# A change to a kernel

A Trainium2 kernel in raw Bass for eight cores. Each change is traced through the code before it is run; then its result is given, and at the end why.

## The inputs

From the reference program:

~~~python
D_MODEL = 1024
BATCH = 32
SEQ = 256
DEPTH = 4
DEC_BATCH = 2
DEC_SEQ = 2048
PAST_LEN = 256
GRID_W = 64
N_HEADS = 8
HEAD_DIM = 64
ATTN_WIDTH = N_HEADS * HEAD_DIM
CONV_WIDTH = D_MODEL // 2
CONV_K = 3
D_FF = 4 * D_MODEL
WIN_R = 8
WIN_C = 16
Q_BLOCK = 128
IN_COLS = 3 * ATTN_WIDTH + 3 * CONV_WIDTH + 2 * D_MODEL
SPLIT_POINTS = (ATTN_WIDTH, 2 * ATTN_WIDTH, 3 * ATTN_WIDTH,
                3 * ATTN_WIDTH + CONV_WIDTH, 3 * ATTN_WIDTH + 2 * CONV_WIDTH,
                3 * ATTN_WIDTH + 3 * CONV_WIDTH, 3 * ATTN_WIDTH + 3 * CONV_WIDTH + D_MODEL)
SCALE = HEAD_DIM ** -0.5
ALPHA = (2.0 * DEPTH) ** 0.25
BETA = (8.0 * DEPTH) ** -0.25
LN_EPS = 1e-5
def setup_inputs(seed: int = 0) -> dict:
    key = jax.random.key(seed)
    ks = jax.random.split(key, 32)
    n = jax.random.normal
    f32 = jnp.float32
    d = D_MODEL
    return {
        'x_prompt': n(ks[0], (BATCH, SEQ, d), f32),
        'x_sample': n(ks[1], (DEC_BATCH, DEC_SEQ, d), f32),
        'cache_k': n(ks[2], (DEC_BATCH, DEPTH, N_HEADS, PAST_LEN, HEAD_DIM), f32),
        'cache_v': n(ks[3], (DEC_BATCH, DEPTH, N_HEADS, PAST_LEN, HEAD_DIM), f32),
        'c': n(ks[4], (DEC_BATCH, d), f32),
        'c_ctx': n(ks[5], (d,), f32),
        'w_mod': n(ks[6], (DEPTH, d, 6 * d), f32) * (0.5 * d ** -0.5),
        'b_mod': n(ks[7], (DEPTH, 6 * d), f32) * 0.01,
        'w_in': n(ks[8], (DEPTH, d, IN_COLS), f32) * d ** -0.5,
        'rpb': n(ks[9], (DEPTH, N_HEADS, 2 * WIN_R - 1, 2 * WIN_C - 1), f32) * 0.5,
        'conv_w': n(ks[10], (DEPTH, CONV_K, CONV_WIDTH), f32) * CONV_K ** -0.5,
        'conv_b': n(ks[11], (DEPTH, CONV_WIDTH), f32) * 0.01,
        'w_attn_proj': n(ks[12], (DEPTH, ATTN_WIDTH, d), f32) * ATTN_WIDTH ** -0.5,
        'w_conv_proj': n(ks[13], (DEPTH, CONV_WIDTH, d), f32) * CONV_WIDTH ** -0.5,
        'w_o': n(ks[14], (DEPTH, d, d), f32) * (BETA * d ** -0.5),
        'ln1_g': 1.0 + 0.01 * n(ks[15], (DEPTH, d), f32),
        'ln1_b': 0.01 * n(ks[16], (DEPTH, d), f32),
        'w1': n(ks[17], (DEPTH, d, D_FF), f32) * d ** -0.5,
        'b1': 0.01 * n(ks[18], (DEPTH, D_FF), f32),
        'w2': n(ks[19], (DEPTH, D_FF, d), f32) * (BETA * D_FF ** -0.5),
        'b2': 0.01 * n(ks[20], (DEPTH, d), f32),
        'ln2_g': 1.0 + 0.01 * n(ks[21], (DEPTH, d), f32),
        'ln2_b': 0.01 * n(ks[22], (DEPTH, d), f32),
    }
~~~

## The kernel

This version passes the check below. Parts that the changes do not touch are left out, as marked.

~~~python
import numpy as np
from contextlib import ExitStack
import concourse.bass as bass
import concourse.mybir as mybir
from concourse.bass_utils import run_bass_kernel_spmd
F32 = mybir.dt.float32
BF16 = mybir.dt.bfloat16
AF = mybir.ActivationFunctionType
ALU = mybir.AluOpType
D = 1024
DEPTH = 4
H = 8
# ... lines 13 to 25 left out
TN = (512, 512, 512, 256, 192)
# ... lines 27 to 34 left out
QBLK = 14
UNITS = ("A0", "A1", "A2", "A3", "A4", "A5", "U0", "U1", "U2", "U3", "G0", "G1", "G2", "G3", "G4", "G5", "G6", "B0", "B1", "M0", "M1", "M2")
UNITS_OF = {"k": ("A0", "A1"), "v": ("A4", "A2"), "q": ("A3", "A5"), "u": ("A0", "A1"), "cg": ("A4", "A2"),
# ... lines 38 to 47 stand in the diff
CO = {}
_at = 0
for _n, _w in (("bmod", 192), ("l1g", 32), ("l1b", 32), ("l2g", 32), ("l2b", 32), ("b1", 128), ("b2", 32), ("cw", 48),
# ... lines 51 to 54 left out
class Counts:
# ... lines 56 to 58 left out
    def sig(self, sem, *names, by=1):
        self.reached[sem] = self.reached.get(sem, 0) + by
        for n in names:
            self.events[n] = (sem, self.reached[sem])
        return self.sems[sem], by
    def at(self, *name):
        if self.table is None:
            return self.sems["pe_out"], 1
        sem, value = self.table[name]
        return self.sems[sem], value
class Ring:
    def __init__(self, n):
        self.n, self.order, self.place = n, [], {}
    def take(self, *name):
        self.place[name] = len(self.order)
        self.order.append(name)
    def slot(self, *name):
        return self.place[name] % self.n
    def before(self, *name):
        k = self.place[name] - self.n
        return self.order[k] if k >= 0 else None
class Places:
    def __init__(self):
        self.last, self.had, self.where = {}, {}, {}
        self.turn = 0
    def take(self, places, *name):
        self.where[name] = tuple(places)
        self.had[name] = [self.last[p] for p in places if p in self.last]
        for p in places:
            self.last[p] = name
# ... lines 89 to 97 left out
def tile_steps(l, t):
# ... lines 99 to 102 left out
        both = [([("x", 0, 0, n, 0), ("x", 1, 0, n, n)], [], 2 * n)]
        groups = ((0, 1, 2), (3, 4))
    else:
        both = [([("x", c, 0, n, 0)], [], n) for c in range(2)]
# ... lines 107 to 112 left out
    steps = []
# ... lines 114 to 131 left out
def beats(l):
    steps = []
    for hp in range(4):
        for t in full_tiles(l):
            ts = tile_steps(l, t)
            for n, (pieces, masks, cols) in enumerate(ts):
                steps.append((hp, t, pieces, masks, cols, n == 0, n == len(ts) - 1))
    groups = [(kind, cc, t) for kind in ("u", "cg") for t, _ in z_tiles(l) for cc in range(4)]
    mods = list(range(4, 12)) if l == 0 else []
    units = []
    for n, w in enumerate(groups):
        if n < 4 * len(mods) and n % 4 == 3:
            units += [("mod", 0, mods[n // 4], 0), ("mod", 0, mods[n // 4], 1)]
        units += [w + (0,), w + (1,)]
    share = [3 if b >= 2 and steps[b - 2][5] else 1 for b in range(len(steps))]
    total, upto, between = sum(share), 0, []
    for b in range(len(steps)):
        between.append(units[upto * len(units) // total:(upto + share[b]) * len(units) // total])
        upto += share[b]
# ... lines 151 to 156 stand in the diff
def plan():
    bank, unit = Places(), Places()
    R = {"p": Ring(NPB), "pt": Ring(NPT), "sc": Ring(NSC)}
    for g in range(4):
        for kh in range(2):
            unit.take((("G0", "G1", "G2", "G3", "G4", "G5", "G6", "U3")[2 * g + kh],), "mod", 0, g, kh)
        bank.rotate("mod", 0, g)
    def use(l, w):
        for kh, u in enumerate(UNITS_OF[w]):
            unit.take((u,), w, l, kh)
# ... lines 167 to 172 left out
    def kv(l, t, n, norm):
# ... lines 174 to 185 left out
    for l in range(DEPTH):
        tiles = full_tiles(l)
        last = tiles[-1]
# ... lines 189 to 195 left out
        for hp in range(4):
# ... lines 197 to 200 left out
        steps, between = beats(l)
# ... lines 202 to 225 left out
        for half in range(2):
# ... lines 227 to 236 left out
        for half in range(2):
# ... lines 238 to 249 left out
        def w1(g, t, norm=None):
            for fc in range(8):
                if norm is not None and fc == 4:
                    sums(l, 1, norm)
                    scratch(l, 1, norm)
                bank.rotate("w1", l, g, t, fc)
                R["pt"].take("w1", l, g, t, fc)
        items = mlp_items(l)
        for g in range(4):
            for n in range(4):
                unit.take((W1_UNITS[g % 2][n],), "w1", l, g, n)
            for n in range(4):
                unit.take((W2_UNITS[g % 2][n],), "w2", l, g, n)
        if l + 1 < DEPTH:
            use(l + 1, "k")
            use(l + 1, "v")
            use(l + 1, "q")
        def mod_half(k):
            m = mod_halves(l, k)
            if m:
                unit.take((MOD_UNITS[(2 * m[0] + m[1]) % 4],), "mod", l + 1, *m)
                if m[1] == 0:
                    bank.take((7,), "mod", l + 1, m[0])
        w1(*items[0], last)
        for k, (g, t) in enumerate(items):
            if k + 1 < len(items):
                w1(*items[k + 1])
            mod_half(2 * k)
            for oc in range(8):
                if g == 3 and t != tiles[0] and oc == 4:
                    sums(l, 2, tiles[tiles.index(t) - 1])
                    scratch(l, 2, tiles[tiles.index(t) - 1])
                bank.rotate("w2", l, g, t, oc)
            mod_half(2 * k + 1)
        if l + 1 == DEPTH:
            sums(l, 2, last)
            scratch(l, 2, last)
    return bank, unit, R
def emit(table):
    nc = bass.Bass("TRN2", target_bir_lowering=False)
    def din(name, shape, dt=F32):
        return nc.dram_tensor(name, list(shape), dt, kind="ExternalInput").ap()
    def dout(name, shape):
        return nc.dram_tensor(name, list(shape), F32, kind="ExternalOutput").ap()
# ... lines 294 to 332 left out
    SC = [SCR[:, 512 * i:512 * (i + 1)] for i in range(NSC)]
# ... lines 334 to 352 left out
    sig, at = C.sig, C.at
    bank, unit, R = plan()
    def ps(*name):
        b = bank.where[name][0]
        return PS[b // 2][:, (b % 2) * 512:(b % 2) * 512 + 512]
# ... lines 358 to 362 left out
    sc = lambda *n: SC[R["sc"].slot(*n)]
# ... lines 364 to 370 left out
    def vslot(chunk):
        return (chunk - 2) % 17
# ... lines 373 to 379 left out
    def like_z(ap, t):
        return ap.rearrange("p (s w) -> p s w", w=256) if t < 3 else ap
    def tensor_program(e):
# ... lines 383 to 388 stand in the diff
            nk = 4 * len(halves)
            for kc in range(nk) if part is None else range(4 * part, 4 * part + 4):
                w = wunit(*halves[kc // 4])[:, kc % 4, :]
                if chunks:
                    e.wait_ge(*at(*chunks, kc))
                mm = e.matmul(ps(*name)[:, 0:n], lhsT=lhs(w, kc), rhs=rhs(w, kc), start=(kc == 0), stop=(kc == nk - 1))
            return mm
        def loaded(*halves):
            for w in halves:
                e.wait_ge(*at("w", *w))
        def mod_half_group(l, g, half):
            if half == 0:
                for kh in range(2):
                    e.wait_ge(*at("w", "mod", l, g, kh))
                claim("mod", l, g)
            for fl in (2 * half, 2 * half + 1):
                for kc in range(8):
                    mm = e.matmul(ps("mod", l, g)[:, 2 * fl:2 * fl + 2],
                                  lhsT=wunit("mod", l, g, kc // 4)[:, kc % 4, fl * 128:(fl + 1) * 128], rhs=SCB[:, kc, :],
                                  start=(kc == 0), stop=(kc == 7))
            if half:
                mm.then_inc(*sig("pe_out", ("w_read", "mod", l, g, 0), ("w_read", "mod", l, g, 1), ("psg", "mod", l, g)))
        def kv(l, t, n, last, norm):
# ... lines 412 to 417 left out
            for i in range(4):
                mm = group(("k", l, t, i), n, wk, lambda w, kc: w[:, i * 128:(i + 1) * 128], lambda w, kc: HM[:, kc, tok(t, n)],
                           chunks=("h", l, t) if t < 4 and i == 0 else None)
                mm.then_inc(*sig("pe_out", ("psg", "k", l, t, i), *([("w_read",) + w for w in wk] if last and i == 3 else [])))
# ... lines 422 to 425 left out
            for i in range(n // 128):
                mm = group(("v", l, t, i), 512, wv, lambda w, kc: HM[:, kc, TS[t] + i * 128:TS[t] + (i + 1) * 128], lambda w, kc: w)
                mm.then_inc(*sig("pe_out", ("psg", "v", l, t, i),
                                 *([("w_read",) + w for w in wv] if last and i == n // 128 - 1 else [])))
        def q_group(l, hp, t, last):
# ... lines 431 to 434 left out
            mm.then_inc(*sig("pe_out", ("psg", "q", l, hp, t), *([("w_read",) + w for w in wq] if last else [])))
        def z_group(kind, l, cc, t, n, half, first, last):
            wz = [(kind, l, 0), (kind, l, 1)]
            if first:
                loaded(*wz)
            mm = group((kind, l, cc, t), n, wz, lambda w, kc: w[:, cc * 128:(cc + 1) * 128], lambda w, kc: HM[:, kc, tok(t, n)],
                       half)
            if half:
                mm.then_inc(*sig("pe_out", ("psg", kind, l, cc, t), *([("w_read",) + w for w in wz] if last else [])))
        def attention(l):
            steps, between = beats(l)
            tiles = full_tiles(l)
            zt = z_tiles(l)
            e.wait_ge(*at("kctx", l))
# ... lines 449 to 460 stand in the diff
                    claim("s", l, b)
                    if first:
                        e.wait_ge(*at("q", l, hp, t))
                    pair = PS[b % 2]
                    for src, idx, q0, q1, off in pieces:
                        for h in range(2):
                            lo, hi = 64 * h, 64 * h + 64
                            if src == "k":
                                lhs = KT[lo:hi, hp, idx * 128:(idx + 1) * 128]
                            else:
                                lhs = KCX[lo:hi, hp, idx * 128:(idx + 1) * 128]
# ... lines 472 to 478 stand in the diff
                    prob = PB[R["p"].slot(l, b - 2)]
                    if first:
                        claim("acc", l, hp, t, 0)
                        claim("acc", l, hp, t, 1)
                    for n, (src, idx, q0, q1, off) in enumerate(pieces):
                        begin, end = first and n == 0, last and n == len(pieces) - 1
                        for part in range(2):
                            for h in range(2):
# ... lines 487 to 492 left out
                                mm = e.matmul(ps("acc", l, hp, t, part)[64 * h:64 * h + 64, q0:q1], lhsT=lhs,
                                              rhs=prob[:, h, off:off + q1 - q0], start=begin, stop=end)
                        if end:
# ... lines 496 to 503 stand in the diff
                for half in range(2):
                    wg = [(f"{gn}{half}", l, 0), (f"{gn}{half}", l, 1)]
                    wp = [(f"{pn}{half}", l, 0)]
                    wb = [("bg", l, 0), ("bg", l, 1)]
                    for t in tiles:
                        n = TN[t]
                        end = t == tiles[-1]
                        for ol in range(4):
                            oc = half * 4 + ol
# ... lines 513 to 516 left out
                            mm.then_inc(*sig("pe_out", ("psg", gn, l, t, oc),
                                             *([("w_read",) + w for w in wg] if end and ol == 3 else [])))
                            if rnd == 0 and half == 1:
# ... lines 520 to 523 left out
                                mm.then_inc(*sig("pe_out", ("psg", "bg", l, t, ol),
# ... lines 525 to 531 left out
                            mm.then_inc(*sig("pe_out", ("psg", pn, l, t, oc), *([("proj", l, rnd)] if end and oc == 7 else []),
                                             *([("w_read",) + w for w in wp] if end and ol == 3 else [])))
        def wo(l, t, last, norm):
# ... lines 535 to 538 left out
            for oc in range(8):
# ... lines 540 to 543 left out
                mm.then_inc(*sig("pe_out", ("psg", "wo", l, t, oc), *([("wo", l, t)] if oc == 7 else []),
                                 *([("w_read",) + w for w in ww[0] + ww[1]] if last and oc == 7 else [])))
        def ln_sums(l, which, t):
# ... lines 547 to 554 left out
            mm.then_inc(*sig("pe_out", ("psg", "sum", l, which, t), ("psg", "sq", l, which, t)))
        def w1(l, g, t, last, norm=None):
            ww = [[("w1", l, g, ch * 2 + kh) for kh in range(2)] for ch in range(2)]
            if t == 0:
                loaded(*ww[0], *ww[1])
            for fc in range(8):
                if norm is not None and fc == 4:
                    ln_sums(l, 1, norm)
                mm = group(("w1", l, g, t, fc), TN[t], ww[fc // 4], lambda w, kc: w[:, (fc % 4) * 128:(fc % 4) * 128 + 128],
                           lambda w, kc: HM[:, kc, tok(t)], chunks=("h2", l, t) if g == 0 and fc == 0 else None)
                mm.then_inc(*sig("pe_out", ("psg", "w1", l, g, t, fc),
                                 *([("w_read",) + w for w in ww[0] + ww[1]] if last and fc == 7 else [])))
        def w2(l, g, t, k, last, norm):
# ... lines 568 to 571 left out
            for oc in range(8):
# ... lines 573 to 576 left out
                mm.then_inc(*sig("pe_out", ("psg", "w2", l, g, t, oc), *([("ff_read", l, k)] if oc == 7 else []),
                                 *([("w_read",) + w for w in ww[0] + ww[1]] if last and oc == 7 else [])))
        def mod_half(l, k):
            m = mod_halves(l, k)
            if m:
                mod_half_group(l + 1, *m)
        e.wait_ge(*at("cond"))
        e.wait_ge(*at("ones"))
        for g in range(4):
            mod_half_group(0, g, 0)
            mod_half_group(0, g, 1)
        for l in range(DEPTH):
            tiles = full_tiles(l)
            kvt = kv_tiles(l)
            for n, (t, nk) in enumerate(kvt):
                kv(l, t, nk, n == len(kvt) - 1, full_tiles(l - 1)[-1] if n == 0 and l else None)
            for hp in range(4):
                for t in tiles:
                    q_group(l, hp, t, hp == 3 and t == tiles[-1])
            attention(l)
            gates(l)
            for n, t in enumerate(tiles):
                wo(l, t, n == len(tiles) - 1, tiles[n - 1] if n else None)
            items = mlp_items(l)
            w1(l, 0, tiles[0], False, tiles[-1])
            for k, (g, t) in enumerate(items):
                if k + 1 < len(items):
                    w1(l, *items[k + 1], items[k + 1][1] == tiles[-1])
                mod_half(l, 2 * k)
                w2(l, g, t, k, t == tiles[-1], tiles[tiles.index(t) - 1] if g == 3 and t != tiles[0] else None)
                mod_half(l, 2 * k + 1)
        ln_sums(DEPTH - 1, 2, full_tiles(DEPTH - 1)[-1])
    def scalar_program(e):
        def staged(name, n):
            freed = R["sc"].before(*name)
            if freed:
                if freed[0] in "kv":
                    e.wait_ge(*at("stg_out", *freed))
                else:
                    e.wait_ge(*at("sc_read", *freed))
            e.activation(out=sc(*name)[:, 0:n], in_=ps(*name)[:, 0:n], func=AF.Identity).then_inc(
                *sig("act_out", ("stg",) + name))
# ... lines 619 to 632 stand in the diff
                e.wait_ge(*(at("spill", l - 1, x) if l else at("h", 0, x)))
            e.activation(out=V[:, vslot(TS[t] // 128 + i), :, :].rearrange("p h (s f) -> p h s f", s=3)[:, :, 0:3:2, :],
                         in_=ps(*name).rearrange("p (h s f) -> p h s f", h=4, s=2), func=AF.Identity).then_inc(
                *sig("act_out", ("psg_read",) + name, *([("v_in", l)] if last else [])))
        def load_em(l, hp, n):
            h, qt = n // 4, n % 4
            k = (l, hp * 2 + h, qt)
            e.wait_ge(*at("ms", *k))
            if n == 0 and hp <= 1:
                for x in ((0, 1), (3,))[hp]:
                    e.wait_ge(*(at("spill", l - 1, x) if l else at("h", 0, x)))
                if hp == 1 and l <= 1:
                    e.wait_ge(*at("h", l, 4))
            if n == 0 and hp >= 2:
                e.wait_ge(*at("em_read", l, hp - 2))
            e.activation(out=EM[hp % 2][:, h, qt * QBLK * 64:(qt + 1) * QBLK * 64], in_=MS[n % 2], func=AF.Exp).then_inc(
                *sig("act_out", ("ms_read",) + k, ("em", l, hp)))
        def attention(l):
            steps, between = beats(l)
# ... lines 652 to 661 stand in the diff
                    hp, t = steps[b - 3][0], steps[b - 3][1]
                    n = TN[t]
                    freed = R["sc"].before("rden", l, hp, t)
                    if freed[0] in "kv":
                        e.wait_ge(*at("stg_out", *freed))
                    else:
                        e.wait_ge(*at("sc_read", *freed))
                    rd = sc("rden", l, hp, t)
                    e.wait_ge(*at("psg", "acc", l, hp, t))
                    e.activation(out=rd[:, 0:n], in_=ps("acc", l, hp, t, 1)[:, 0:n], func=AF.Ln).then_inc(
# ... lines 672 to 675 left out
                if b < nb:
                    hp, t, pieces, masks, cols, first, last = steps[b]
                    freed = R["p"].before(l, b)
                    if freed:
                        e.wait_ge(*at("p_read", *freed))
                    e.wait_ge(*at("psg", "s", l, b))
                    pair = PS[b % 2][:, :].rearrange("p (e n) -> p e n", e=2)[:, :, 0:cols]
                    prob = PB[R["p"].slot(l, b)][:, :, 0:cols]
# ... lines 684 to 686 left out
                    elif not masks:
                        e.activation(out=prob, in_=pair, func=AF.Exp, scale=SCALE).then_inc(
                            *sig("act_out", ("e", l, b), ("p", l, b), ("psg_read", "s", l, b)))
# ... lines 690 to 696 stand in the diff
        def gates(l):
            tiles = full_tiles(l)
            for rnd, gn in enumerate(("ga", "gc")):
                for half in range(2):
                    for t in tiles:
                        for ol in range(4):
                            oc = half * 4 + ol
                            freed = R["pt"].before(gn, l, t, oc)
                            if freed:
                                e.wait_ge(*at("pt_read", *freed))
                            e.wait_ge(*at("psg", gn, l, t, oc))
                            e.activation(out=pt(gn, l, t, oc)[:, 0:TN[t]], in_=ps(gn, l, t, oc)[:, 0:TN[t]],
                                         func=AF.Sigmoid).then_inc(
                                *sig("act_out", (gn, l, t, oc), ("psg_read", gn, l, t, oc)))
        def ybys(l, which, t, c):
            n = TN[t]
            e.wait_ge(*at("x_sum", l, which, t, c))
            if which == 1 and c == 0:
                e.wait_ge(*at("wo", l, t))
            if which == 2 and c == 0 and t != 0:
                ts = full_tiles(l)
                e.wait_ge(*at("psg", "sq", l, 2, ts[ts.index(t) - 1]))
# ... lines 719 to 721 left out
        def rstd(l, which, t):
            n = TN[t]
            buf = sc("rstd", l, which, t)
            e.wait_ge(*at("var", l, which, t))
            e.activation(out=buf[:, 0:n], in_=buf[:, 0:n], func=AF.Ln, bias=EPSC[:, 0:1], scale=1.0).then_inc(
                *sig("act_out", ("var_ln", l, which, t)))
            e.wait_ge(*at("var_ln", l, which, t))
            e.activation(out=buf[:, 0:n], in_=buf[:, 0:n], func=AF.Exp, scale=-0.5).then_inc(
                *sig("act_out", ("rstd", l, which, t)))
        def modulated(l, which, t, c):
            k, names = (3, ("h2", l, t)) if which == 1 else (0, ("h", l + 1, t))
            if which == 2 and l + 1 == DEPTH:
                return
            e.wait_ge(*at("x_norm", l, which, t, c))
            e.activation(out=HM[:, c, tok(t)], in_=xt(t)[:, c, :], func=AF.Identity, bias=der(k + 1, t, c),
                         scale=der(k, t, c)).then_inc(*sig("act_out", names + (c,), names))
        def square(l, k, fc):
            g, t = mlp_items(l)[k]
            if fc == 0 and k >= 2:
                e.wait_ge(*at("ff_read", l, k - 2))
            e.wait_ge(*at("relu", l, g, t, fc))
            e.activation(out=HID[k % 2][:, fc, 0:TN[t]], in_=pt("w1", l, g, t, fc)[:, 0:TN[t]], func=AF.Square).then_inc(
                *sig("act_out", ("ff", l, g, t, fc), ("pt_read", "w1", l, g, t, fc)))
# ... lines 745 to 778 stand in the diff
            tiles = full_tiles(l)
            kvt = kv_tiles(l + 1) if l + 1 < DEPTH else ()
# ... lines 781 to 791 stand in the diff
        def kv_evict(l, n, c):
            kvt = kv_tiles(l)
            t, nk = kvt[n]
            end = n == len(kvt) - 1
            if c < 4:
                k_evict(l, t, c, nk, end and c == 3)
            elif c - 4 < nk // 128:
                v_evict(l, t, c - 4, end and c - 4 == nk // 128 - 1)
# ... lines 800 to 813 left out
    def vector_program(e):
        def mod_in(l, g):
            e.wait_ge(*at("psg", "mod", l, g))
            b0 = CO["bmod"] + l * 48 + g * 4
            e.tensor_tensor(out=MODV[:, l % 2, g * 4:g * 4 + 4, :], in0=ps("mod", l, g)[:, 0:8].rearrange("p (f k) -> p f k", k=2),
                            in1=CST[:, b0:b0 + 4].unsqueeze(2).to_broadcast([128, 4, 2]), op=ALU.add).then_inc(
                *sig("dve_out", ("modv", l, g), ("psg_read", "mod", l, g)))
# ... lines 821 to 826 left out
            e.tensor_scalar_mul(out=DER[:, 2, :, :], in0=modv(l, 2), scalar1=1.0 / ALPHA).then_inc(*sig("dve_out", ("g_mix", l)))
            e.tensor_scalar_mul(out=DER[:, 5, :, :], in0=modv(l, 5), scalar1=1.0 / ALPHA).then_inc(*sig("dve_out", ("g_ff", l)))
# ... lines 829 to 833 left out
            e.tensor_scalar_add(out=DER[:, 3, :, :], in0=modv(l, 4), scalar1=1.0).then_inc(*sig("dve_out", ("sc2", l)))
# ... lines 835 to 844 left out
            e.tensor_scalar_add(out=DER[:, 0, :, :], in0=modv(l, 1), scalar1=1.0).then_inc(*sig("dve_out", ("sc1", l)))
            e.wait_ge(*at("sc1", l))
            if l == 0:
                e.tensor_scalar_add(out=DER[:, 1, :, :], in0=modv(l, 0), scalar1=0.0).then_inc(*sig("dve_out", ("der_h", l)))
# ... lines 849 to 857 left out
        def attention(l):
            steps, between = beats(l)
            tiles = full_tiles(l)
            zt = z_tiles(l)
            nb = len(steps)
            def evict_between(units):
                for kind, cc, zt_, half in units:
# ... lines 865 to 867 left out
                    elif half:
# ... lines 869 to 871 left out
                        e.wait_ge(*at("psg", kind, l, cc, zt_))
# ... lines 873 to 879 left out
            for hp in range(1, 4, 2):
                for t in tiles:
                    e.wait_ge(*at("psg", "q", l, hp, t))
                    e.tensor_copy(out=QA[:, hp, tok(t)], in_=ps("q", l, hp, t)[:, 0:TN[t]]).then_inc(
                        *sig("dve_out", ("q", l, hp, t), ("psg_read", "q", l, hp, t)))
            for b in range(nb + 3):
                if b < nb:
                    evict_between(between[b])
                if b >= 3 and steps[b - 3][6]:
# ... lines 889 to 891 left out
                    e.tensor_tensor(out=QA[:, hp, tok(t)], in0=ps("acc", l, hp, t, 0)[:, 0:n],
                                    in1=sc("rden", l, hp, t)[:, 0:n], op=ALU.mult).then_inc(
# ... lines 894 to 896 left out
                hp, t, pieces, masks, cols, first, last = steps[b]
# ... lines 898 to 906 left out
        def halo(l):
# ... lines 908 to 911 left out
            e.tensor_tensor(out=zb[:, :, 1:7, 0], in0=zb[:, :, 0:6, 256], in1=fl(0, 6), op=ALU.mult).then_inc(*sig("dve_out"))
# ... lines 913 to 916 left out
                                op=ALU.mult).then_inc(*sig("dve_out"))
            else:
                e.memset(Z[:, :, EZ - 1:EZ], 0.0).then_inc(*sig("dve_out"))
# ... lines 920 to 925 stand in the diff
            freed = R["sc"].before("conv", l, t, cc)
            if freed[0] in "kv":
                e.wait_ge(*at("stg_out", *freed))
            s = like_z(sc("conv", l, t, cc)[:, 0:n], t)
# ... lines 930 to 937 left out
        def gates(l):
            tiles = full_tiles(l)
            for half in range(2):
                for t in tiles:
                    n = TN[t]
                    for ol in range(4):
                        oc = half * 4 + ol
                        if half == 1:
                            conv(l, t, ol)
                            e.wait_ge(*at("conv", l, t, ol))
                            e.wait_ge(*at("psg", "bg", l, t, ol))
                            e.tensor_tensor(out=zview(ol, t, 1), in0=like_z(ps("bg", l, t, ol)[:, 0:n], t),
                                            in1=like_z(sc("conv", l, t, ol)[:, 0:n], t), op=ALU.mult).then_inc(
                                *sig("dve_out", ("bgz", l, t, ol), ("psg_read", "bg", l, t, ol), ("sc_read", "conv", l, t, ol)))
                        e.wait_ge(*at("ga", l, t, oc))
                        e.wait_ge(*at("psg", "ap", l, t, oc))
# ... lines 954 to 956 left out
            for half in range(2):
                for t in tiles:
                    n = TN[t]
                    for ol in range(4):
                        oc = half * 4 + ol
                        freed = R["pt"].before("gconv", l, t, oc)
                        if freed:
                            e.wait_ge(*at("pt_read", *freed))
                        tmp = pt("gconv", l, t, oc)
                        e.wait_ge(*at("gc", l, t, oc))
                        e.wait_ge(*at("psg", "cp", l, t, oc))
# ... lines 968 to 973 left out
        def residual(l, which, name, t, oc, kind, after=None):
            if after:
                e.wait_ge(*at(*after))
            e.wait_ge(*at("psg", *name))
# ... lines 978 to 980 left out
        def ln_chain(l, which, t):
            n = TN[t]
            mean, var, sq = (sc(x, l, which, t)[:, 0:n] for x in ("mean", "rstd", "nmr"))
            for x in ("mean", "rstd", "nmr"):
                freed = R["sc"].before(x, l, which, t)
                if freed and freed[0] in "kv":
                    e.wait_ge(*at("stg_out", *freed))
            e.wait_ge(*at("psg", "sum", l, which, t))
            e.tensor_scalar_mul(out=mean, in0=ps("sum", l, which, t)[:, 0:n], scalar1=1.0 / D).then_inc(
                *sig("dve_out", ("mean", l, which, t), ("psg_read", "sum", l, which, t)))
            e.wait_ge(*at("mean", l, which, t))
            e.tensor_tensor(out=sq, in0=mean, in1=mean, op=ALU.mult).then_inc(*sig("dve_out", ("mean_sq", l, which, t)))
            e.wait_ge(*at("mean_sq", l, which, t))
            e.scalar_tensor_tensor(out=var, in0=ps("sq", l, which, t)[:, 0:n], scalar=1.0 / D, in1=sq, op0=ALU.mult,
                                   op1=ALU.subtract).then_inc(
                *sig("dve_out", ("var", l, which, t), ("psg_read", "sq", l, which, t)))
        def ln_shift(l, which, t):
            n = TN[t]
            mean, rs, nmr = (sc(x, l, which, t)[:, 0:n] for x in ("mean", "rstd", "nmr"))
            e.wait_ge(*at("rstd", l, which, t))
            e.scalar_tensor_tensor(out=nmr, in0=mean, scalar=-1.0, in1=rs, op0=ALU.mult, op1=ALU.mult).then_inc(
                *sig("dve_out", ("nmr", l, which, t), ("sc_read", "mean", l, which, t)))
        def ln_apply(l, which, t, c):
            n = TN[t]
            x = xt(t)[:, c, :]
            if c == 0:
                ln_shift(l, which, t)
            e.tensor_tensor(out=x, in0=x, in1=sc("rstd", l, which, t)[:, 0:n], op=ALU.mult).then_inc(
                *sig("dve_out", ("x_rstd", l, which, t, c), ("sc_read", "rstd", l, which, t)))
            e.wait_ge(*at("x_rstd", l, which, t, c))
            e.tensor_tensor(out=x, in0=x, in1=sc("nmr", l, which, t)[:, 0:n], op=ALU.add).then_inc(
                *sig("dve_out", ("x_norm", l, which, t, c), ("sc_read", "nmr", l, which, t)))
        def relu(l, g, t, fc):
            freed = R["pt"].before("w1", l, g, t, fc)
            if freed:
                e.wait_ge(*at("pt_read", *freed))
            e.wait_ge(*at("psg", "w1", l, g, t, fc))
            e.tensor_scalar(out=pt("w1", l, g, t, fc)[:, 0:TN[t]], in0=ps("w1", l, g, t, fc)[:, 0:TN[t]],
                            scalar1=cst("b1", l * 32 + g * 8 + fc), scalar2=0.0, op0=ALU.add, op1=ALU.max).then_inc(
                *sig("dve_out", ("relu", l, g, t, fc), ("psg_read", "w1", l, g, t, fc)))
        def mod_turn(l, k):
            m = mod_halves(l, k)
            if m and m[1]:
                mod_in(l + 1, m[0])
        def mlp(l):
# ... lines 1026 to 1065 stand in the diff
            for c in range(8):
                ln_apply(l, 2, tiles[-1], c)
        e.memset(ONES[:, :], 1.0).then_inc(*sig("dve_out"))
# ... lines 1069 to 1073 left out
        for t in range(5):
# ... lines 1075 to 1078 left out
            if t == 4:
                e.wait_ge(*at("xk"))
                for c in range(8):
# ... lines 1082 to 1087 stand in the diff
            mlp(l)
    def gpsimd_program(e):
        def load(wd, l, r0, c0, *name):
            for freed in unit.had[name]:
                e.wait_ge(*at("w_read", *freed))
            e.dma_start(out=wunit(*name), in_=wd[l, r0:r0 + 512, c0:c0 + 512].rearrange("(k p) n -> p k n", p=128)).then_inc(
# ... lines 1094 to 1101 left out
        def affine(l, which, t):
            if which == 2 and t == 4:
                return
            for c in range(8):
                if which == 1:
                    g, b, after = cst("l1g", l * 8 + c), der(6, t, c), ("h2", l, t, c)
                else:
                    g, b = cst("l2g", l * 8 + c), cst("l2b", l * 8 + c)
                    after = ("h", l + 1, t, c) if l + 1 < DEPTH else ("x_norm", l, 2, t, c)
                e.wait_ge(*at(*after))
                e.tensor_scalar(out=xt(t)[:, c, :], in0=xt(t)[:, c, :], scalar1=g, scalar2=b, op0=ALU.mult, op1=ALU.add).then_inc(
                    *sig("pool_out", ("x_next", l, which, t, c)))
        def load_mod(l, g, kh):
            load(wmod_d, l, kh * 512, g * 512, "mod", l, g, kh)
        def mod_half(l, k):
            m = mod_halves(l, k)
            if m:
                load_mod(l + 1, *m)
# ... lines 1120 to 1128 left out
        for l in range(DEPTH):
# ... lines 1130 to 1147 left out
            for ch in range(2):
                for kh in range(2):
                    load(wo_d, l, kh * 512, ch * 512, "wo", l, ch * 2 + kh)
            items = mlp_items(l)
            def load_w1(g):
                for ch in range(2):
                    for kh in range(2):
                        load(w1_d, l, kh * 512, g * 1024 + ch * 512, "w1", l, g, ch * 2 + kh)
            def load_w2(g):
                for ch in range(2):
                    for kh in range(2):
# ... lines 1159 to 1175 stand in the diff
                    load_w2(2)
                if k == 4 * nt - 3:
# ... lines 1178 to 1184 stand in the diff
            for t in tiles:
                affine(l, 2, t)
    def sync_program(e):
        def kv_out(l, t):
            for w in "kv":
                for i in range(4 if w == "k" else TN[t] // 128):
                    k = R["sc"].slot(w, l, t, i)
                    e.wait_ge(*at("stg", w, l, t, i))
                    if w == "k":
                        e.dma_start(out=kT_o[l, i * 128:(i + 1) * 128, tok(t)], in_=SC[k][:, 0:TN[t]]).then_inc(
                            *sig(f"stage{k}", ("stg_out", w, l, t, i), by=16))
# ... lines 1196 to 1198 left out
        def spill(l, t):
            e.wait_ge(*at("x_next", l, 2, t, 7))
            e.dma_start(out=xs_d[t][:, :], in_=X[:, XOFF[t]:XOFF[t] + 8 * TN[t]]).then_inc(
# ... lines 1202 to 1212 left out
        def back(l, t):
# ... lines 1214 to 1216 left out
            e.dma_start(out=X[:, XOFF[t]:XOFF[t] + 8 * TN[t]], in_=src[:, :]).then_inc(
                *sig(f"x_in{t}", ("x_back", l, t), by=16))
        e.dma_start(out=CST[:, :], in_=const_d[:, :]).then_inc(*sig("const_in", ("const",), by=16))
        for t in range(5):
# ... lines 1221 to 1223 left out
            e.dma_start(out=X[:, XOFF[t]:XOFF[t] + 8 * TN[t]], in_=x_d[t][:, :]).then_inc(*sig(f"x_in{t}", ("x", t), by=16))
# ... lines 1225 to 1246 left out
        for t in range(4):
            e.wait_ge(*at("x_next", DEPTH - 1, 2, t, 7))
            e.dma_start(out=y_o[t][:, :], in_=X[:, XOFF[t]:XOFF[t] + 8 * TN[t]]).then_inc(*sig("y_out", ("y",), by=16))
        e.wait_ge(*at("y"))
        for k in range(NSC):
            last = [n for n in R["sc"].order if R["sc"].slot(*n) == k and n[0] in "kv"][-1]
            e.wait_ge(*at("stg_out", *last))
# ... lines 1254 to 1290 left out
    for c, (j0, j1), at, base in places:
# ... lines 1292 to 1312 left out
def kernel(x_prompt, x_sample, cache_k, cache_v, c, c_ctx, w_mod, b_mod, w_in, rpb, conv_w, conv_b,
# ... lines 1314 to 1321 left out
    for core in range(NCORES):
# ... lines 1323 to 1365 left out
    R = res.results
# ... lines 1367 to 1376 left out
    for core in range(NCORES):
# ... lines 1378 to 1389 left out
~~~

## The check

Each version is built for the chip and then run in the instruction-level simulator with its race detector on. The run must end, and the outputs must be finite and agree with the reference within bounds. A version can fail by a data race, a semaphore race, a deadlock, NaN or inf, wrong values, a read of memory that it has not written, or a refusal by the build. The simulator fills memory that was never written with NaN and refuses most reads of bytes that still belong to an earlier tile.

## Change 1, to the kernel above

~~~diff
--- before.py
+++ after.py
@@ -38,10 +38,11 @@
             "ga0": ("A0", "A1"), "bg": ("A4", "A2"), "ap0": ("A3",), "ga1": ("B0", "B1"), "ap1": ("A5",),
             "gc0": ("A0", "A1"), "cp0": ("A3",), "gc1": ("A4", "A2"), "cp1": ("A5",), "wo": ("U0", "U1", "U2", "U3")}
 W1_UNITS = (("A0", "A1", "A4", "A2"), ("U2", "U3", "G0", "G1"))
-MOD_UNITS = ("G6", "M0", "M1", "M2")
-MOD_AT = 3
+MOD_UNITS = ("M1", "M2", "G6", "M0")
+MOD_AT = 4
 W2_UNITS = (("A3", "A5", "U0", "U1"), ("G2", "G3", "G4", "G5"))
 NPB, NPT, NSC = 5, 6, 6
+STAGED_BY_DVE = (2, 3)
 SEMS = (("pe_out", "act_out", "dve_out", "pool_out", "const_in", "kv_x_in", "kctx_in", "vctx_in", "mask0", "mask1", "y_out")
         + tuple(f"x_in{t}" for t in range(5)) + tuple(f"spill{t}" for t in range(4))
         + tuple(f"stage{k}" for k in range(NSC)) + tuple("w_" + u for u in UNITS))
@@ -151,6 +152,20 @@
     return steps, between
 def mlp_items(l):
     return [(g, t) for g in range(4) for t in full_tiles(l)]
+def norm_blocks(nt):
+    blocks = [("wo", n) for n in range(2, nt)] + [("w1", 0), ("w1", 1)]
+    for k in range(nt - 1):
+        blocks += [("w2", k), ("w1", k + 2)]
+    halves = [(j, 4 * h) for j in range(nt) for h in range(2)]
+    out = {blocks[0]: halves[0:2]}
+    for b, h in zip(blocks[1:], halves[2:]):
+        out[b] = [h]
+    return out
+def norm_chunks(nt, block, c):
+    halves = norm_blocks(nt).get(block, [])
+    if len(halves) == 2:
+        return [(halves[c // 4][0], halves[c // 4][1] + c % 4)]
+    return [(j, c0 + c) for j, c0 in halves if c < 4]
 def mod_halves(l, k):
     j = k - MOD_AT
     return (j // 2, j % 2) if l + 1 < DEPTH and 0 <= j < 24 else None
@@ -383,6 +398,8 @@
         def claim(*name):
             for freed in bank.had[name]:
                 e.wait_ge(*at("psg_read", *freed))
+                if freed[0] in ("k", "v") and freed[2] in STAGED_BY_DVE:
+                    e.wait_ge(*at("stg", *freed))
         def group(name, n, halves, lhs, rhs, part=None, chunks=None):
             if not part:
                 claim(*name)
@@ -449,12 +466,6 @@
             e.wait_ge(*at("vctx", l))
             e.wait_ge(*at("k_in", l))
             e.wait_ge(*at("v_in", l))
-            def dense(units):
-                for kind, i, j, half in units:
-                    if kind == "mod":
-                        mod_half_group(0, j, half)
-                    else:
-                        z_group(kind, l, i, j, dict(zt)[j], half, i == 0 and j == 0 and half == 0, i == 3 and j == zt[-1][0])
             for b in range(len(steps) + 2):
                 if b < len(steps):
                     hp, t, pieces, masks, cols, first, last = steps[b]
@@ -472,7 +483,11 @@
                             mm = e.matmul(pair[:, 512 * h + off:512 * h + off + q1 - q0], lhsT=lhs,
                                           rhs=QA[lo:hi, hp, TS[t] + q0:TS[t] + q1], start=True, stop=True)
                     mm.then_inc(*sig("pe_out", ("psg", "s", l, b)))
-                    dense(between[b][:1])
+                    for kind, i, j, half in between[b]:
+                        if kind == "mod":
+                            mod_half_group(0, j, half)
+                        else:
+                            z_group(kind, l, i, j, dict(zt)[j], half, i == 0 and j == 0 and half == 0, i == 3 and j == zt[-1][0])
                 if b >= 2:
                     hp, t, pieces, masks, cols, first, last = steps[b - 2]
                     e.wait_ge(*at("p", l, b - 2))
@@ -496,8 +511,6 @@
                             mm.then_inc(*sig("pe_out", ("psg", "acc", l, hp, t), ("p_read", l, b - 2), ("pv", l)))
                     if not last:
                         mm.then_inc(*sig("pe_out", ("p_read", l, b - 2)))
-                if b < len(steps):
-                    dense(between[b][1:])
         def gates(l):
             tiles = full_tiles(l)
             for rnd, (gn, pn) in enumerate((("ga", "ap"), ("gc", "cp"))):
@@ -619,14 +632,14 @@
         def k_evict(l, t, i, n, last):
             name = ("k", l, t, i)
             e.wait_ge(*at("psg", *name))
-            if t < 4:
+            if t < 2:
                 staged(name, n)
             e.activation(out=KT[:, i, tok(t, n)], in_=ps(*name)[:, 0:n], func=AF.Identity).then_inc(
                 *sig("act_out", ("psg_read",) + name, *([("k_in", l)] if last else [])))
         def v_evict(l, t, i, last):
             name = ("v", l, t, i)
             e.wait_ge(*at("psg", *name))
-            if t < 4:
+            if t < 2:
                 staged(name, 512)
             if (t, i) in ((0, 0), (1, 3)):
                 x = 1 if t == 0 else 2
@@ -652,10 +665,12 @@
             tiles = full_tiles(l)
             nb = len(steps)
             for hp in range(0, 4, 2):
-                for t in tiles:
+                for n, t in enumerate(tiles):
                     e.wait_ge(*at("psg", "q", l, hp, t))
                     e.activation(out=QA[:, hp, tok(t)], in_=ps("q", l, hp, t)[:, 0:TN[t]], func=AF.Identity).then_inc(
                         *sig("act_out", ("q", l, hp, t), ("psg_read", "q", l, hp, t)))
+                    if n < 4:
+                        load_em(l, 1, 2 * hp + n)
             starts = [b for b in range(nb) if steps[b][5] and steps[b][1] == 0] + [nb]
             for b in range(nb + 3):
                 if b >= 3 and steps[b - 3][6]:
@@ -690,7 +705,7 @@
                     else:
                         e.activation(out=prob, in_=pair, func=AF.Exp, scale=SCALE).then_inc(
                             *sig("act_out", ("e", l, b), ("psg_read", "s", l, b)))
-                    if hp < 3:
+                    if 1 <= hp < 3:
                         at_b = b - starts[hp]
                         if at_b % 2 == 0 and at_b < 16:
                             load_em(l, hp + 1, at_b // 2)
@@ -745,34 +760,39 @@
         def mlp(l):
             tiles = full_tiles(l)
             nt = len(tiles)
+            items = mlp_items(l)
+            def norm_beside(block, c):
+                for j, chunk in norm_chunks(nt, block, c):
+                    modulated(l, 1, tiles[j], chunk)
             for n, t in enumerate(tiles):
                 for c in range(8):
                     ybys(l, 1, t, c)
-                    if n >= 2:
-                        modulated(l, 1, tiles[n - 2], c)
+                    norm_beside(("wo", n), c)
                 if n:
                     rstd(l, 1, tiles[n - 1])
             for c in range(8):
                 square(l, 0, c)
-                modulated(l, 1, tiles[nt - 2], c)
+                norm_beside(("w1", 0), c)
             rstd(l, 1, tiles[-1])
             for c in range(8):
                 square(l, 1, c)
-                modulated(l, 1, tiles[-1], c)
-            items = mlp_items(l)
+                norm_beside(("w1", 1), c)
             for k, (g, t) in enumerate(items):
                 n = tiles.index(t)
                 end = k + 1 == len(items)
                 if not end and k >= 1:
                     for c in range(8):
                         square(l, k + 1, c)
-                        if g == 3 and n >= 2:
+                        norm_beside(("w1", k + 1), c)
+                        if g == 3 and n >= 2 and c < 4:
                             modulated(l, 2, tiles[n - 2], c)
+                for c in range(8):
+                    norm_beside(("w2", k), c)
                 if g == 3:
                     for c in range(8):
                         ybys(l, 2, t, c)
-                        if n >= 2 and end:
-                            modulated(l, 2, tiles[n - 2], c)
+                        if n >= 2 and c < 4:
+                            modulated(l, 2, tiles[n - 2], c if end else 4 + c)
                     if n:
                         rstd(l, 2, tiles[n - 1])
         def ln_tail(l):
@@ -781,11 +801,13 @@
             for n in range(max(2, len(kvt))):
                 if n == 1:
                     rstd(l, 2, tiles[-1])
-                for c in range(10):
+                for c in range(12):
+                    if n == 0 and c < 4:
+                        modulated(l, 2, tiles[-3], 4 + c)
                     if c < 8 and n < len(kvt):
                         kv_evict(l + 1, n, c)
-                    if c >= 2 and n < 2:
-                        modulated(l, 2, tiles[len(tiles) - 2 + n], c - 2)
+                    if c >= 4 and n < 2:
+                        modulated(l, 2, tiles[len(tiles) - 2 + n], c - 4)
                 if n < min(4, len(kvt)):
                     load_em(l + 1, 0, 2 * n)
                     load_em(l + 1, 0, 2 * n + 1)
@@ -920,6 +942,14 @@
             e.tensor_tensor(out=zb[:, :, 0:6, 257], in0=zb[:, :, 1:7, 1], in1=fl(0, 6), op=ALU.mult).then_inc(
                 *sig("dve_out", ("halo", l)))
             e.wait_ge(*at("halo", l))
+        def kv_staged(l):
+            for t in STAGED_BY_DVE:
+                for name, n in [(("k", l, t, i), TN[t]) for i in range(4)] + [(("v", l, t, i), 512) for i in range(TN[t] // 128)]:
+                    freed = R["sc"].before(*name)
+                    if freed:
+                        e.wait_ge(*at(*(("stg_out",) if freed[0] in "kv" else ("sc_read",)), *freed))
+                    e.wait_ge(*at("psg", *name))
+                    e.tensor_copy(out=sc(*name)[:, 0:n], in_=ps(*name)[:, 0:n]).then_inc(*sig("dve_out", ("stg",) + name))
         def conv(l, t, cc):
             n = TN[t]
             wb = CO["cw"] + (l * 4 + cc) * 3
@@ -1026,40 +1056,47 @@
             tiles = full_tiles(l)
             nt = len(tiles)
             items = mlp_items(l)
+            def norm_beside(block, c):
+                for j, chunk in norm_chunks(nt, block, c):
+                    ln_apply(l, 1, tiles[j], chunk)
             for n, t in enumerate(tiles):
                 e.wait_ge(*at("x_back", l, t))
                 for c in range(8):
                     residual(l, 1, ("wo", l, t, c), t, c, 2)
-                    if n >= 2:
-                        ln_apply(l, 1, tiles[n - 2], c)
+                    norm_beside(("wo", n), c)
                     if n and c == 5:
                         ln_chain(l, 1, tiles[n - 1])
             for c in range(8):
                 relu(l, *items[0], c)
-                ln_apply(l, 1, tiles[nt - 2], c)
+                norm_beside(("w1", 0), c)
                 if c == 5:
                     ln_chain(l, 1, tiles[-1])
             for c in range(8):
                 relu(l, *items[1], c)
-                ln_apply(l, 1, tiles[-1], c)
+                norm_beside(("w1", 1), c)
             for k, (g, t) in enumerate(items):
                 n = tiles.index(t)
-                if k + 1 < len(items) and k >= 1:
+                end = k + 1 == len(items)
+                if not end and k >= 1:
                     for c in range(8):
                         relu(l, *items[k + 1], c)
-                        if g == 3 and n >= 2:
+                        norm_beside(("w1", k + 1), c)
+                        if c == 3:
+                            mod_turn(l, 2 * k - 1)
+                        if g == 3 and n >= 2 and c < 4:
                             ln_apply(l, 2, tiles[n - 2], c)
                 for oc in range(8):
                     after = ("x_next", l, 1, t, oc) if g == 0 else ("x_acc", "w2", l, g - 1, t, oc)
                     residual(l, 2, ("w2", l, g, t, oc), t, oc, 5, after)
-                    if oc == 3:
-                        mod_turn(l, 2 * k)
-                    if g == 3 and n >= 2 and k + 1 == len(items):
-                        ln_apply(l, 2, tiles[n - 2], oc)
+                    norm_beside(("w2", k), oc)
+                    if g == 3 and n >= 2 and oc < 4:
+                        ln_apply(l, 2, tiles[n - 2], oc if end else 4 + oc)
                     if g == 3 and n and oc == 5:
                         ln_chain(l, 2, tiles[n - 1])
                 if g == 3 and n == 0 and l + 1 < DEPTH:
                     derive_next(l + 1)
+            for c in range(4, 8):
+                ln_apply(l, 2, tiles[nt - 3], c)
             for c in range(8):
                 ln_apply(l, 2, tiles[nt - 2], c)
             ln_chain(l, 2, tiles[-1])
@@ -1082,6 +1119,7 @@
                     e.tensor_scalar(out=HM[:, c, NFULL:NKV], in0=XK[:, c, :], scalar1=der(0, t, c), scalar2=der(1, t, c),
                                     op0=ALU.mult, op1=ALU.add).then_inc(*sig("dve_out", ("h", 0, t)))
         for l in range(DEPTH):
+            kv_staged(l)
             attention(l)
             derive(l)
             gates(l)
@@ -1159,17 +1197,21 @@
                         load(w2_d, l, g * 1024 + kh * 512, ch * 512, "w2", l, g, ch * 2 + kh)
             load_w1(0)
             nt = len(tiles)
-            for t in tiles[:nt - 2]:
-                affine(l, 1, t)
+            affine(l, 1, tiles[0])
             load_w2(0)
-            affine(l, 1, tiles[nt - 2])
+            affine(l, 1, tiles[1])
             e.wait_ge(*at("psg", "sq", l, 1, tiles[-1]))
             load_w1(1)
             load_w2(1)
             if l + 1 < DEPTH:
                 load_ctx(l + 1)
+            for t in tiles[2:-1]:
+                affine(l, 1, t)
+            e.wait_ge(*at("h2", l, tiles[-1], 7))
+            for k in range(-4, 0):
+                mod_half(l, k + 5)
             affine(l, 1, tiles[-1])
-            for k in range(-3, 2 * len(items)):
+            for k in range(2 * len(items)):
                 if k == 2 * nt - 3:
                     load_w1(2)
                 if k == 2 * nt - 1:
@@ -1178,7 +1220,7 @@
                     load_w1(3)
                 if k == 4 * nt - 1:
                     load_w2(3)
-                mod_half(l, k + 4)
+                mod_half(l, k + 5)
             if l + 1 < DEPTH:
                 for w in ("k", "v", "q"):
                     load_in(l + 1, w)
~~~

### Trace

1. The diff, hunk by hunk.
 - Constants: `MOD_UNITS` rotated, `MOD_AT` 3 to 4, new `STAGED_BY_DVE = (2, 3)`.
 - `norm_blocks`/`norm_chunks`: a table that spreads layer norm 1 in half tiles over the wo, w1 and w2 blocks.
 - `claim` on TensorE: for k/v groups of tiles 2 and 3 it also waits on `stg`.
 - `attention` on TensorE: all of `between[b]` now goes before the probability matmuls.
 - `k_evict`/`v_evict` on ScalarE: `staged` only for `t < 2`.
 - ScalarE `attention`: the `load_em` calls for head pair 1 move beside the q evictions.
 - ScalarE and VectorE `mlp`: `norm_beside`, half-tile layer norm 2, `mod_turn` moved. `ln_tail`: 12 trips.
 - VectorE: new `kv_staged(l)`, copying PSUM k/v groups to SC slots; called before `attention(l)`.
 - GpSimd: `affine`, `load_*` and `mod_half` reordered.

2. `MOD_AT` and the mod loads. On TensorE j = 0 and j = 1 fall at k = 4 and 5. On GpSimd `for k in range(-4, 0): mod_half(l, k + 5)` covers 1 to 4, so only j = 0 is loaded there; the main loop starts at 5 with j = 1. TensorE half 0 waits on both halves' loads at item 2. GpSimd reaches j = 1 after `h2` of the last tile. With five tiles that comes from the ("w1", 3) block, whose matmuls TensorE issues before `mod_half(l, 4)`. No cycle appears. `mod_turn(l, 2 * k - 1)` ends at 27 with k = 14, inside the relu loop for 16 items.

3. `dense` folded into one loop. The same units run in the same beat, now before the step b-2 matmuls. `group` claims its bank only when `part` is 0 or None. `z_group` accumulations still run parts 0 and 1 in order. The bank plan is in an unprinted part, so nothing more can be read from it.

4. `load_em` beside q. With four or five tiles, `2 * hp + n` gives n = 0..3 at hp = 0 and 4..7 at hp = 2, all eight loads once. Its wait `at("ms", ...)` depends on mask DMAs, whose issue is unprinted.

5. `kv_staged`: who reads each k/v bank, and what keeps the readers apart? For tile 2, i = 0 of layer 0, TensorE finishes with `sig("pe_out", ("psg", "k", l, t, i), ...)`.
 - ScalarE: `e.wait_ge(*at("psg", *name))`, then `e.activation(out=KT[:, i, tok(t, n)], in_=ps(*name)[:, 0:n], ...)`. With t = 2 the staging activation is skipped.
 - VectorE: a wait on the SC slot's earlier holder, `e.wait_ge(*at("psg", *name))`, then `e.tensor_copy(out=sc(*name)[:, 0:n], in_=ps(*name)[:, 0:n])`.
 Both engines read `ps("k", 0, 2, 0)`: one bank, all 128 partitions, 512 columns, and both are released by the same `pe_out` value.

6. Does another wait order those two reads? VectorE's other wait is on `stg_out` or `sc_read` of the SC slot's previous holder, which concerns the SBUF slot and not ScalarE's eviction of this group. ScalarE's `k_evict` has no wait on `stg`. The `claim` lines, `e.wait_ge(*at("psg_read", *freed))` and `e.wait_ge(*at("stg", *freed))`, hold the next TensorE write until both reads are done; they order write after reads, not read against read.
 In the version before, one engine made both reads in turn: `staged` and the KT activation were on ScalarE. That order is what the change removes.
 The Trainium skill's page "PSUM — Partial Sum Buffer" says two engines may not touch one bank and quadrant at the same time, ScalarE read with VectorE read included; the hardware does not arbitrate, raises PSUM_COLLISION, and colliding readers mostly get wrong data. So the new pair is an unguarded bank conflict. It recurs for the four k groups of tile 2, its four v groups (`512 // 128 = 4`), and tile 3's four k and two v groups, in each layer.

7. Are the new operands otherwise legal? A VectorE `tensor_copy` with one PSUM input and an fp32 SBUF output is allowed. The slot was taken in the plan under the same names, and the sync engine waits on `stg`, now signalled by `dve_out`.

8. Layer norm scratch. `affine` is called over `tiles` and guards `which == 2 and t == 4`, which shows a layer where tile 4 is in the list; tiles 0 to 3 are spilled or output throughout, so that layer has nt = 5. Then `norm_blocks(5)` gives wo2: tile 0; wo3: (1,0); wo4: (1,4); w1 0: (2,0); w1 1: (2,4); w2 0: (3,0); w1 2: (3,4); w2 1: (4,0); w1 3: (4,4).
 Each tile holds mean, rstd and nmr in a ring of `NSC = 6`, so tile 4 takes the slots of tile 2. `ln_chain(l, 1, tiles[-1])` runs at w1 0, c = 5, while chunks 4 to 7 of tile 2 are applied in w1 1. Does a line protect them? `ln_chain` waits only when `freed[0] in "kv"`; here it is mean, rstd or nmr.

9. Consequence of step 8. VectorE overwrites columns 0:192 of tile 2's statistics before their last use. ScalarE's `rstd(l, 1, tiles[-1])` then rewrites the rstd slot in place with Ln and Exp, having waited on `var` only. VectorE meanwhile runs `relu(l, *items[1], 0)` and `ln_apply` of tile 2 chunk 4, reading that slot. That relu is index 8 in the six-slot pt ring and waits for square 2, which is before `rstd` on ScalarE. So ScalarE's writes and VectorE's reads are unordered: a second race, with wrong numbers behind it. With nt = 4, tile 1's second half sits at w1 0, c = 0..3, before c = 5, and is safe.

10. Remaining places. For tile 3 of five, w2 0 and w1 2 precede its use by TensorE at item 3; tile 4 is finished at w1 3, before item 4. `affine` of tile 2 needs `h2` from w1 1, ahead of the residual of item 2. In `ln_tail`, tiles[-3] chunks 4..7 match VectorE's `range(4, 8)`. No deadlock emerges from the printed lines.

11. Weighing. The first fault met is in layer 0's k/v stage: ScalarE and VectorE are both released by one `psg` increment onto one PSUM bank, with nothing ordering them. The scratch overwrite comes later in that layer's MLP and is also a race. The forecast is a data race, with wrong values as the weaker alternative if reads against reads are not reported and the scratch race is missed.

Verdict before the run: it fails with a data race (chance of passing: 4 in 100).

### Result

The version failed with a data race.

~~~text
PsumBankConflict: PSUM bank conflict (core 0): DVE READ(PS3) and the earlier Activation READ(PS3) both use PSUM bank 6, partitions 0-31, and nothing orders them: the earlier instruction is Activation instruction #38 and engine DVE is only synchronized with Activation instructions through #24.
Prior Instruction I-26165 : ACT Activation out=[dt.bfloat16@GK_set+1280:[[14336, 128], [1, 512]]] in=[dt.float32@PS3_set:[[1024, 128], [1, 512]], 0, 1, 0] func=ActivationFunctionType.Identity  update:S[s_act_out]++1
Current Instruction I-31757 : DVE TensorCopy out=[dt.float32@SCR_set+2048:[[3072, 128], [1, 512]]] in=[dt.float32@PS3_set:[[1024, 128], [1, 512]]]  update:S[s_dve_out]++1
~~~

## Trying a fix

Steps 5 and 6 found it: `Activation READ(PS3)` is `k_evict`, `DVE READ(PS3)` is `kv_staged`, meeting in bank 6; `SCR_set+2048` is slot 4, tile 2's first k group. The copy must wait for `psg_read`. Steps 8 and 9's overwrite needs tile 2 applied before `ln_chain` of tile 4.

~~~diff
--- before.py
+++ after.py
@@ -158,6 +158,6 @@
         blocks += [("w2", k), ("w1", k + 2)]
     halves = [(j, 4 * h) for j in range(nt) for h in range(2)]
-    out = {blocks[0]: halves[0:2]}
-    for b, h in zip(blocks[1:], halves[2:]):
+    out = {b: halves[2 * n:2 * n + 2] for n, b in enumerate(blocks[:nt - 3])}
+    for b, h in zip(blocks[nt - 3:], halves[2 * (nt - 3):]):
         out[b] = [h]
     return out
@@ -950,4 +950,5 @@
                         e.wait_ge(*at(*(("stg_out",) if freed[0] in "kv" else ("sc_read",)), *freed))
                     e.wait_ge(*at("psg", *name))
+                    e.wait_ge(*at("psg_read", *name))
                     e.tensor_copy(out=sc(*name)[:, 0:n], in_=ps(*name)[:, 0:n]).then_inc(*sig("dve_out", ("stg",) + name))
         def conv(l, t, cc):
~~~

ScalarE's eviction now precedes each VectorE staging copy, and `claim` still holds TensorE for both. With five tiles, wo3 takes tile 1 whole and tile 2 ends at w1 0, c = 3, before `ln_chain` at c = 5; four tiles keep their table. ScalarE waits for no staging of tiles 2 and 3, so a new cycle is unlikely. The unprinted bank plan and sync order may hide another fault. Chance of passing: 72 in 100.

The patched version failed with a data race.

~~~text
RaceCondition: Single-core race (core 0)
READ(SCR) without proper synchronization with prior op WRITE(SCR) which is DVE instruction #1686, but this READ is only synchronized with DVE instructions through #1682.
Prior Instruction I-35882 : DVE TensorScalarPtr out=[dt.float32@SCR_set:[[3072, 128], [1, 512]]] in=[dt.float32@PS0_set:[[1024, 128], [1, 512]], 0.0009765625] op0=AluOpType.mult reverse0=False op1=AluOpType.bypass reverse1=False apply_transpose=False is_tensor_scalar_addr=False is_scalar_tensor_tensor=False is_tensor_tensor_scan=False negate_second_output=False  update:S[s_dve_out]++1
Current Instruction I-13970 :  PE Matmult out=[dt.float32@PS3_set+516:[[1024, 128], [1, 2]]] in=[dt.bfloat16@SCB_set+8:[[16, 128], [1, 2]], dt.bfloat16@SCR_set+256:[[6144, 128], [1, 128]]] start_tensor_calc=False stop_tensor_calc=False tile_size=(128, 128) tile_position=(0, 0) 
~~~

### A second try, on top of the first

The bank conflict is gone and another fault it hid shows. The scalar 0.0009765625 is 1/D: the writer is `ln_chain`'s mean, in scratch slot 0. `SCB_set+8` with `SCR_set+256` is kc 4, fl 2: the second half of a mod group, whose kh 1 unit, likely M0, lies in the scratch. `MOD_AT` 4 puts half 23 at k = 27, after `w2` of item 13; the rotated `MOD_UNITS` gives it `M0`. With four tiles, item 13's `ln_sums` releases tile 0's `ln_chain` at oc 5, before `mod_half(l, 27)` has read. With `MOD_AT` 3 the last half came at k = 26, ahead of that `w2`. The mean must wait for group 11's `w_read`. Waiting in `ln_chain` keeps the new schedule; restoring `MOD_AT` would also undo `mod_turn(l, 2 * k - 1)`, which needs odd halves there.

~~~diff
--- before.py
+++ after.py
@@ -1013,4 +1013,6 @@
             n = TN[t]
             mean, var, sq = (sc(x, l, which, t)[:, 0:n] for x in ("mean", "rstd", "nmr"))
+            if which == 2 and l + 1 < DEPTH:
+                e.wait_ge(*at("w_read", "mod", l + 1, 11, 1))
             for x in ("mean", "rstd", "nmr"):
                 freed = R["sc"].before(x, l, which, t)
~~~

Every layer norm 2 scratch write now follows the last mod read. VectorE holds at item 13 after residual 5 until `w2` and half 23 are issued; TensorE then needs only banks already freed by earlier residuals, and loads that GpSimd issues independently, so no cycle is expected. With five tiles group 11 ends before item 16. Layer norm 1 is covered by the wait on `h2`. The unprinted bank rotation and an as yet unseen later race are the risks. Chance of passing: 73 in 100.

The patched version passed the check.

The last run confirms the eviction wait and the `w_read` wait together; the patched version was not run on a chip. Both faults shown are cured. The second wait is wider than needed where tile 0's slots miss `M0`. That unit's place in the scratch is not in the printed lines; it is read from the message, since group 11's kh 1 weights are `M0` and the matmul reads them from the start of `SCR`. The `norm_blocks` hunk is unproven alone. "ScalarE waits for no staging of tiles 2 and 3" is false: `rden` waits on `stg_out`, likely of tile 3, which `kv_staged` precedes.

## Why change 1 failed

The rule is a skill page's, and the message reports its breach: two engines may not use one bank and quadrant at once, ScalarE-read with VectorE-read included. Before the change both reads were ScalarE's, in program order. A chip raises `PSUM_COLLISION` and mostly returns wrong data, so it would be harmed if the reads overlap.

The second rule is the one for shared SBUF bytes: a write by one engine must wait for another engine's last read of what lay there. Before the change no separate wait was needed. TensorE issued the last mod half ahead of the `w2` that holds the `ln_sums`, so the increment that released VectorE's first statistics came after that read. A chip would be harmed there too: weights overwritten while TensorE still needs them give a wrong modulation vector for the next layer.

The trace in hindsight. The forecast was right. Steps 5 and 6 decided it. The first result settles that the detector reports read against read when two engines use one PSUM bank and quadrant and nothing orders them.

Step 2 followed the moved mod halves for cycles and for their last `mod_turn`, but did not ask which bytes the last half still reads when layer norm 2 begins. That was a fault too, and it showed only once the bank conflict was gone.

The fault of steps 8 and 9 is neither confirmed nor refuted: no run reported it, and the first try mended it together with the conflict. Its recount holds for five tiles: `ln_chain` at ("w1", 0), c = 5, precedes tile 2's chunks 4 to 7 in ("w1", 1). In the patched version those chunks come at ("w1", 0), c = 0 to 3. Which layers have five tiles rested on left-out lines.

To carry over. When a second copy of a PSUM group moves to another engine, check that a wait orders the two engines' reads of that bank against each other; a wait before the bank's next write does not. When a read is moved later, check what may by then write the bytes it reads.
